# A change to a kernel

A Trainium2 kernel in raw Bass. Each change is traced through the code before it is run; then its result is given, and at the end why.

## The inputs

From the reference program:

~~~python
D_MODEL = 1024
BATCH = 1
SEQ = 256
DEPTH = 1
GRID_W = 64
CTX_LEN = 256
N_BRANCH = 3
D_BR = D_MODEL // 2
HY_ORDER = 2
HY_BANDS = 16
HY_POS_DIM = 1 + 2 * HY_BANDS
HY_FILTER_HID = 64
HY_DECAY_SLOW = 3.07
HY_DECAY_FAST = 15.35
FN_GROUPS = 4
FN_GROUP_W = D_BR // FN_GROUPS
ML_HEADS = 4
ML_HD = D_BR // ML_HEADS
ML_CHUNK = 128
ML_FGATE_LO = 3.0
ML_FGATE_HI = 6.0
P_HY = 3 * D_BR
P_FN = D_BR
P_ML = 4 * D_BR
P_MLG = 4 * ML_HEADS
P_GATE = N_BRANCH * D_MODEL
OFF_FN = P_HY
OFF_ML = OFF_FN + P_FN
OFF_MLG = OFF_ML + P_ML
OFF_GATE = OFF_MLG + P_MLG
P_TOT = OFF_GATE + P_GATE
MOE_GROUPS = 4
MOE_PER_GROUP = 4
MOE_EXPERTS = MOE_GROUPS * MOE_PER_GROUP
MOE_TOPK = 2
EXPERT_HID = D_MODEL // 4
EPS = 1e-6
DEPTH_2 = 2
HEAD_DIM = 64
D_MIX = D_MODEL
A_HEADS = (3 * D_MIX) // (8 * HEAD_DIM)
A_WIDTH = A_HEADS * HEAD_DIM
IDX_HEADS = 4
IDX_DIM = HEAD_DIM
DSA_TOPK_MAX = 256
B_HEADS = D_MIX // (4 * HEAD_DIM)
B_QK_DIM = HEAD_DIM // 2
B_WIDTH = B_HEADS * HEAD_DIM
def setup_inputs(seed=0):
    out = dict(first_inputs(seed))
    for name, value in second_inputs(seed + 1).items():
        if name != "x":
            out[name + "_2"] = value
    return out
def setup_inputs(seed=0):
    import zlib
    import numpy as np
    out = dict(_drawn_inputs(seed))
    spreads = {}
    factors = {'norm1_w': 3.059,
     'norm2_w': 5.322,
     'hy_f_freq': 3.845,
     'ml_conv_b': 8.0,
     'ml_norm_w': 5.69,
     'moe_rg_b': 8.0,
     'moe_re_b': 8.0,
     'diff_lambda_2': 3.7,
     'diff_subln_2': 8.0,
     'g_attn_2': 6.464,
     'g_ffn_2': 5.451,
     'g_final_2': 5.578}
    for name, (base, spread) in spreads.items():
        noise = np.random.default_rng([zlib.crc32(name.encode()), seed]).standard_normal(out[name].shape)
        drawn = base * np.exp(spread * noise) if base else spread * noise
        out[name] = __import__('jax').numpy.asarray(drawn.astype(out[name].dtype))
    for name, factor in factors.items():
        out[name] = (out[name] * factor).astype(out[name].dtype)
    return out
~~~

## The kernel

This version passes the check below. Parts that the changes do not touch are left out, as marked.

~~~python
import math
from contextlib import ExitStack
import concourse.bass as bass
import numpy as np
from concourse import mybir
F32 = mybir.dt.float32
I32 = mybir.dt.int32
ALU = mybir.AluOpType
ACT = mybir.ActivationFunctionType
AX = mybir.AxisListType
P = 128
T = 256
NT = T // P
D = 1024
KD = D // P
DBR = D // 2
# ... lines 17 to 27 left out
A_H, B_H, C_H, HD = 6, 4, 6, 64
# ... lines 29 to 37 left out
NS = 3
SLOT = 6144
CONST = {}
# ... lines 41 to 44 left out
    CONST[_n] = (_at, _w)
    _at += _w
NTABLE = _at
NCONST = NTABLE
# ... lines 49 to 66 left out
    for name, src, at, n in COLS:
# ... lines 68 to 91 left out
def shape_constants():
    blob = np.zeros((P, NTABLE), np.float32)
# ... lines 94 to 96 left out
    def rows(a):
# ... lines 98 to 134 left out
PASSES = ("q", "k", "kc", "v", "vc", "o", "vh", "x1", "x2", "fn")
# ... lines 136 to 141 left out
NROW = 2 * NA - 4
SUMMED_AT = 128
C_AT = {"c_ctx": 0, "c": 6, "c_2": 26}
MERGE_ORDER = (2, 1, 0)
QUAD = 4608
def unit_order():
# ... lines 148 to 155 left out
    rest = [("merge", j) for j in range(6)] + [("out1", j) for j in range(2)]
    return loads + rest, releases + rest
LOADS, RELEASES = unit_order()
STAGES = ([("moe1", 12 * G1, 1), ("in2_0", 6, 0), ("ada2", 1, 0), ("out2_0", 2, 0)]
          + NCH * [("ada2", 1, 0), ("ff", 1, 0)] + [("in2_1", 6, 0), ("out2_1", 2, 0), ("moe2", 35 * E2, 1)])
SUMS_BEFORE = {}
ADA_GROUP = {3: 0, 7: 1, NCH - 1: 2}
def half_done(sem, p, half):
    name = PASSES[p]
# ... lines 165 to 171 stand in the diff
def moe_steps(name):
    return [(j, c, w) for j in range(MOE_JOBS[name]) for c, w in enumerate(MOE_WIDTHS[name])]
def unit_plan():
    plan, n, wide = {}, 0, 0
    used, full, cfull = [0] * NCELL, [0] * NS, [0] * NCELL
    order = {unit: i + 1 for i, unit in enumerate(RELEASES)}
    at, quads = [0] * (NS * SLOT // 512), [0] * 4
    for name, j in LOADS:
        if name in ("merge", "out1"):
            s = wide % NS
            wide, full[s] = wide + 1, full[s] + 1
            span, count = range(12 * s, 12 * s + 12), full[s]
        else:
            s = min(range(4), key=lambda i: at[9 * i])
            quads[s] += 1
            span, count = range(9 * s, 9 * s + 9), quads[s]
        plan.setdefault(name, {})[j] = (s, max(at[i] for i in span), count)
        for i in span:
# ... lines 190 to 196 stand in the diff
        n += 1
        used[cell], cfull[cell] = n, cfull[cell] + 1
        return entry
    summed = {}
# ... lines 201 to 216 stand in the diff
        entries = []
        for j in range(count):
            s, j0 = wide % NS, len(plan.get(name, ((),))[0])
            entries.append((s, max(used[3 * s:3 * s + 3]), full[s] + 1))
            wide, full[s] = wide + 1, full[s] + 1
# ... lines 222 to 225 left out
            else:
                n += 1
                used[3 * s:3 * s + 3] = [n] * 3
        plan[name] = (plan.get(name, ((),))[0] + tuple(entries),)
    return plan
PLAN = unit_plan()
# ... lines 232 to 249 left out
R_AS, R_AR = 6144, 12288
R_MG, R_MA, R_MT, R_YA, R_HE, R_SE, R_ST, R_YE, R_IOTA, R_MW, R_YB, R_ROW = 0, 2048, 4096, 6144, 8192, 9728, 9920, 10944, 11968, 12096, 12288, 14400
# ... lines 252 to 255 left out
TURN_BANK = {"index": 4, "B": 4, "A0": 2, "A1": 7, "A2": 2, "C0": 2, "C1": 2, "C2": 2}
def turned_count(l, name):
    return len(TURNS) * l + list(TURNS).index(name) + 1
JOBS = [(br, h0, n, qb) for br, h0, n in (("B", 0, 4), ("B", 4, 4), ("A", 0, 4), ("A", 4, 2), ("C", 0, 4), ("C", 4, 2))
# ... lines 260 to 266 left out
TRS = ("x1", "ctx", "x2", "a0", "f0", "a1", "f1")
PAIRS, TILE = {4: (0, 2, 1, 3), 2: (0, 1)}, {4: 1, 2: 2}
LAM_INIT = [0.8 - 0.6 * math.exp(-0.3 * l) for l in range(2)]
def build(nc, A, blob_in, out):
    with ExitStack() as ctx:
        def sb(name, shape, dt=F32):
            return ctx.enter_context(nc.sbuf_tensor(name, shape, dt))
        sems = {}
        def sem(name):
            if name not in sems:
                sems[name] = ctx.enter_context(nc.semaphore(name))
            return sems[name]
        ring = sb("ring", [P, NS, SLOT])
        blob = sb("blob", [P, NCONST])
# ... lines 281 to 284 left out
        late = sb("late", [P, 2 * D])
        grow = sb("grow", [P, 2, D])
        arena = sb("arena", [P, ARENA])
        rowv = sb("rowv", [P, 2 * DBR])
# ... lines 289 to 312 left out
        dn = sb("dn", [P, 16])
# ... lines 314 to 338 left out
        h_flat = hT[:, :, :].rearrange("p k n -> p (k n)")
# ... lines 340 to 353 left out
        macc = late[:, :].rearrange("p (k n) -> p k n", k=KD)
        sgm = rowv[:, :].rearrange("p (i m n) -> p i m n", i=2, m=2)
        h3 = region(R_H3, NT, 2, 2, DBR)
        srow = region(R_SQ, 2 * DBR)
        xn2 = xn[:, :].rearrange("p (b n) -> p b n", b=NT)
        hTc = late[:, :].rearrange("p (k n) -> p k n", k=KD)
        all_ps = ps[:, :, :].rearrange("p b n -> p (b n)")
        full = [sem(f"slot{s}_full") for s in range(NS)]
# ... lines 362 to 372 stand in the diff
        one_head = [rowv[:, :].rearrange("p (h n) -> p h n", h=4), late[:, 0:D].rearrange("p (h n) -> p h n", h=4)]
        def pq(b, o, ri):
            at_ = R_PQ[b, o] + ri * DBR
            return arena[:, at_:at_ + DBR]
        def sq(b, o, ri):
            at_ = R_SQ + o * 2048 + b * 1024 + ri * DBR
            return arena[:, at_:at_ + DBR]
        rows_of = {name: nc.dram_tensor(f"rows_{name}", ((MOE_JOBS[name] - 1) * CAP, D), F32).ap() for name in MOE_JOBS}
# ... lines 381 to 387 stand in the diff
            def enter(entry):
                s, free, _ = entry
                if free:
                    sp.wait_ge(used, free)
                return s
            def columns(s, src, width, of=ring, ready=full):
                dst = of[:, s, 0:KD * width].rearrange("p (k n) -> p k n", k=KD)
                for a, b in ((0, 3), (3, 6), (6, 8)):
                    sp.dma_start(dst[:, a:b, :], src[a * P:b * P, :].rearrange("(k p) n -> p k n", p=P)).then_inc(ready[s], 16)
            def chunk(s, wg, wu, wd):
                for i, w in enumerate((wg, wu)):
                    sp.dma_start(ring[:, s, i * 2048:(i + 1) * 2048].rearrange("p (k n) -> p k n", k=KD),
                                 w.rearrange("(k p) n -> p k n", p=P)).then_inc(full[s], 16)
                sp.dma_start(ring[:, s, 4096:SLOT].rearrange("p (k n) -> p k n", k=2),
                             wd.rearrange("(k p) n -> p k n", p=P)).then_inc(full[s], 16)
            def straight(name, j):
                if (name, j) in SUMS_BEFORE:
                    sp.wait_ge(sem("ada_sum"), len(SUMMED) + SUMS_BEFORE[name, j])
# ... lines 406 to 426 left out
            def gate_and_branch(s, j):
                k, half = MERGE_ORDER[j // 2], j % 2
                src = A["w_in"][0, :, GATE0 + (2 * k + half) * 512:GATE0 + (2 * k + half + 1) * 512]
                dst = ring[:, s, 0:4096].rearrange("p (k n) -> p k n", k=KD)
                for a in (0, 4):
                    sp.dma_start(dst[:, a:a + 4, :],
                                 src[a * P:(a + 4) * P, :].rearrange("(k p) n -> p k n", p=P)).then_inc(full[s], 16)
                sp.dma_start(ring[:, s, 4096:SLOT].rearrange("p (k n) -> p k n", k=NBR),
                             A["w_branch"][0, k, :, half * 512:(half + 1) * 512].rearrange("(k p) n -> p k n", p=P)
# ... lines 436 to 438 left out
            done = {}
            g1, u1, d1 = A["moe_w_gate"][0], A["moe_w_up"][0], A["moe_w_down"][0]
            g2, u2, d2 = A["w_exp_gate_2"][0], A["w_exp_up_2"][0], A["w_exp_down_2"][0]
            def gate_up_cell(name, step, k):
# ... lines 443 to 451 stand in the diff
                    else:
                        sp.dma_start(dst, w2[job, rows, base:base + width]).then_inc(cell_full[cell], 16)
            def down_cell(name, step, m):
# ... lines 455 to 468 stand in the diff
                    if step < len(steps):
                        for k in range(KD):
                            gate_up_cell(name, step, k)
                    if step:
                        for m in range(steps[step - 1][2] // 256):
                            down_cell(name, step - 1, m)
            moe_cells("moe1")
            for name, n, _ in STAGES[1:-1]:
# ... lines 477 to 479 left out
            moe_cells("moe2")
            for b in range(NT):
                sp.wait_ge(sem("y_final"), b + 1)
                sp.dma_start(out[0, b * P:(b + 1) * P, :], xn2[:, b, :]).then_inc(sem("stored"), 16)
            sp.wait_ge(sem("stored"), 16 * NT)
# ... lines 485 to 491 stand in the diff
            pool.dma_start(rowv[:, :], A["b_in"][0, ML0 + 2 * DBR:MLG0].partition_broadcast(P)).then_inc(sem("rows_in"), 16)
            pool.dma_start(mlnw[:, :], A["ml_norm_w"][0].partition_broadcast(P)).then_inc(sem("rows_in"), 16)
            pool.dma_start(rb1[:, 0:4], A["moe_rg_b"][0].partition_broadcast(P)).then_inc(sem("rows_in"), 16)
            pool.dma_start(rb1[:, 4:20], A["moe_re_b"][0].partition_broadcast(P)).then_inc(sem("rows_in"), 16)
            pool.dma_start(rw[:, :, 0:4], A["moe_rg_w"][0].rearrange("(k p) n -> p k n", p=P)).then_inc(sem("rows_in"), 16)
            pool.dma_start(rw[:, :, 4:20], A["moe_re_w"][0].rearrange("(k p) n -> p k n", p=P)).then_inc(sem("rows_in"), 16)
            pool.dma_start(subln[:, :, :].rearrange("p a b -> p (a b)"),
                           A["diff_subln_2"].rearrange("a b -> (a b)").partition_broadcast(P)).then_inc(sem("rows_in"), 16)
            pool.dma_start(posi[:, :], A["positions_2"][0].rearrange("(b p) -> p b", p=P), allow_slow_non_contiguous=True).then_inc(sem("rows_in"), 16)
            pool.wait_ge(sem("hy_u"), 3)
            pool.dma_start(lamr[:, :, :, :].rearrange("p a b c -> p (a b c)"),
                           A["diff_lambda_2"].rearrange("a b c -> (a b c)").partition_broadcast(P)).then_inc(sem("rows_in"), 16)
            for name in ("moe1", "moe2"):
                for r0 in range(0, MOE_JOBS[name] * CAP, T):
# ... lines 506 to 513 stand in the diff
                pool.wait_ge(sem("flag"), i + 1)
                over = pool.value_load(flags[P - 1:P, i:i + 1], min_val=0, max_val=1)
                with pool.If(over > 0):
                    pool.drain()
                with pool.Else():
                    pool.wait_ge(sem(f"{name}_index"), 1)
                    pool.wait_ge(sem(f"{name}_sorted"), 16 * n_filled[name])
                    for t_ in range(picked[name]):
                        for b in range(NT):
                            pool.indirect_dma_start(sorted_of[name][:, :],
# ... lines 524 to 532 stand in the diff
                    for t_ in range(picked[name]):
                        for b in range(NT):
                            dst = region((R_YA, R_YB)[t_], NT, D)[:, b, :]
                            pool.indirect_dma_start(dst, None, rows_of[name][:, :],
# ... lines 537 to 540 left out
        def _(pe):
            mm = nc.tensor.matmul
            def busy(n, bank, at=0):
                for _ in range(n):
                    mm(ps[:, bank, at:at + T], const("ones"), blob[:, 0:T], start=True, stop=True)
            def unit(entry):
                s, _, n = entry
# ... lines 548 to 557 left out
            def ada_columns(g):
                pe.wait_ge(sem("strip_in"), STRIPS_1 + g + 1)
                rows = region(R_AR, 512)
# ... lines 561 to 570 left out
            def strip_rows(i):
# ... lines 572 to 574 left out
                s, _, n = PLAN[name][0][u]
# ... lines 576 to 578 left out
                at, rows = (0, 32) if i < 4 else (C_AT["c" if name == "ada0" else "c_2"] - (i - 4), NROW)
# ... lines 580 to 584 left out
                last.then_inc(sem("strip_mm") if i < 4 or i == LAST_STRIP else used, 1)
            def strip_columns(i):
                name, u = ADA_UNITS[i]
                s = PLAN[name][0][u][0]
                if i in SUMMED:
                    pe.wait_ge(sem("ada_sum"), SUMMED.index(i) + 1)
# ... lines 591 to 600 left out
                for m in range(4):
                    if i == LAST_STRIP:
                        dst = ps[:, 3, o + m:o + m + 4 * NROW - 3:4]
                    else:
                        dst = ps[:, 3, o + n * m:o + n * m + n]
                    last = mm(dst, quads[:, s, 4096 + m * P:4096 + (m + 1) * P], w, start=True, stop=True)
                last.then_inc(used, 1)
# ... lines 608 to 635 left out
            def turn(name, bank=4, fill=(0, 0), spare=0):
                i = TRS.index(name)
                for b in range(NT):
                    busy(fill[b], spare)
                    pe.wait_ge(sem("normed"), NT * i + b + 1)
# ... lines 641 to 645 left out
            def hT_part(name, k):
                if k % 2 == 0:
                    pe.wait_ge(sem("hT_low" if k < KD // 2 else "hT_high"), 2 * TRS.index(name) + 1 + (k % 4) // 2)
# ... lines 649 to 676 left out
            def done_sem(p, last):
                if PASSES[p] in ("k", "v"):
                    last.then_inc(sem("half_mm"), 1)
                else:
                    last.then_inc(used, 1)
            def piece(p, i):
                s, _, n = entries[IN1_UNIT[PASSES[p]]]
# ... lines 684 to 725 left out
            def gate_rows_in():
                pe.wait_ge(sem("rows_in"), 16 * N_ROWS_IN)
# ... lines 728 to 734 left out
            def gates_apart():
                pe.wait_ge(sem("ml_ready"), 2)
                pe.wait_ge(sem("rows_in"), 16 * N_ROWS_IN)
# ... lines 738 to 858 left out
            def branch_of(n):
# ... lines 860 to 870 left out
                if n % 2:
                    last.then_inc(used, 1)
# ... lines 873 to 949 left out
            def out_proj(name, src, ready=None):
                slots_ = [0, 0]
                for b in range(NT):
                    for half, entry in enumerate(PLAN[name][0]):
# ... lines 954 to 960 left out
                        if b:
                            last.then_inc(used, 1)
                    if b == 0:
                        last.then_inc(sem("first_rows_mm"), 1)
            def chunk_mm(s, n, first, last_, src=hT, cols=T, base=4, group=None):
# ... lines 966 to 988 left out
                m_.then_inc(used, 1)
            def moe_mm(name, i):
# ... lines 991 to 993 left out
                he, actT, actT8 = region(R_HE, 2, KD, CAP), region(R_MT, 2, 4, T), region(R_MT, 8, T)
                per_e = 4 if name == "moe1" else 1
# ... lines 996 to 1002 left out
                pe.wait_ge(sem("flag"), i + 1)
                over = pe.value_load(flags[P - 1:P, i:i + 1], min_val=0, max_val=1)
                def gate_up(k, entry, n, blocks, src, base, count):
                    cell = entry[0]
# ... lines 1007 to 1013 stand in the diff
                    last.then_inc(used, 1)
                def down(m, entry, rows, blocks, bank, opens, closes, count):
                    cell = entry[0]
                    pe.wait_ge(cell_full[cell], count)
                    for r in range(2):
                        o = (2 * m + r) * 32
# ... lines 1020 to 1038 stand in the diff
                            last = nc.tensor.transpose(ps[0:CAP, x0 + 2, b * P:(b + 1) * P], sel[:, b, :], ident)
                    if name == "moe1" and j == 0:
                        pe.wait_ge(sem("weighted"), 1)
                    for t_ in range(NB if name == "moe1" else 0):
# ... lines 1043 to 1052 left out
                def small():
                    gather(0, 3)
                    gathered = 1
                    for s in range(len(steps) + 1):
# ... lines 1057 to 1062 left out
                        job, c, width = steps[s] if s < len(steps) else (jobs, 0, 0)
# ... lines 1064 to 1135 left out
            def router(name, i):
                for r in range(2):
                    pe.wait_ge(sem("hT_high" if r else "hT_low"), 2 * TRS.index(name) + 2)
# ... lines 1139 to 1153 left out
            for l in range(2):
# ... lines 1155 to 1159 left out
                def project(j, b, ks):
# ... lines 1161 to 1171 left out
                    if ks[-1] == KD - 1:
                        if b:
                            last.then_inc(used, 1)
                        else:
                            last.then_inc(sem("projected"), 1)
                whole, first, second = range(KD), range(KD // 2), range(KD // 2, KD)
# ... lines 1178 to 1197 left out
                def scores(j):
# ... lines 1199 to 1202 left out
                    for k in range(n):
# ... lines 1204 to 1206 left out
                        else:
                            i, tile = PAIRS[n][k], TILE[n] * k
                            h = h0 + i
                            rows = slice(64 * (h % 2), 64 * (h % 2) + 64)
# ... lines 1211 to 1345 left out
                        pe.wait_ge(sem("yT_late"), l + 1)
                out_proj(f"out2_{l}", hT, rows_turned)
                turn(f"f{l}", fill=(0, 6))
                if l == 0:
# ... lines 1350 to 1356 stand in the diff
            moe_mm("moe2", 1)
        @block.scalar
        def _(act):
            ac = nc.scalar.activation
            def sqrt_of(i, width, src, dst):
                act.wait_ge(sem("ms"), i)
                ac(dst, src, ACT.Sqrt).then_inc(sem("std"), 1)
            def row_std(src, b, at, scale=1.0):
                ac(region(R_MA, D), src[:, b, :], ACT.Square, scale=scale, accum_out=st[:, at + b:at + b + 1])
                act.drain()
                ac(st[:, at + 2 + b:at + 3 + b], st[:, at + b:at + b + 1], ACT.Sqrt, scale=1.0 / D, bias=const("eps")
# ... lines 1368 to 1376 left out
            act.dma_start(colv[:, :], A["columns"][:, :]).then_inc(sem("cols_in"), 16)
            act.dma_start(blob[:, 0:NEARLY], blob_in[:, 0:NEARLY]).then_inc(sem("ident_in"), 16)
            act.dma_start(h_flat[0:64, 0:NFILT], A["filter"][:, :]).then_inc(sem("filter_in"), 16)
            act.dma_start(x[:, :, :], A["x"][0].rearrange("(b p) d -> p b d", p=P)).then_inc(sem("x_in"), 16)
            act.dma_start(fw3, A["hy_f_w3"][0]).then_inc(sem("w3_in"), 16)
            act.dma_start(late[:, :].rearrange("p (b d) -> p b d", b=NT),
                          A["ctx"][0].rearrange("(b p) d -> p b d", p=P)).then_inc(sem("ctx_in"), 16)
            act.dma_start(blob[:, NEARLY:NFILTER], blob_in[:, NEARLY:NFILTER]).then_inc(sem("spectra_tables_in"), 16)
# ... lines 1385 to 1402 left out
            act.wait_ge(sem("filter_a"), 1)
            ac(fb, fa, ACT.Sin).then_inc(sem("filter_h"), 1)
            strip_in(0)
            sqrt_of(1, 2, st[:, 0:2], std)
# ... lines 1407 to 1413 stand in the diff
            for b in range(NT):
                ac(region(R_EXP + 2048 * b, 2048), region(R_DEC, 2048), ACT.Exp, scale=const("tneg")[:, b:b + 1]).then_inc(sem("decay"), 1)
            strip_in(2)
            strip_in(3)
            act.wait_ge(sem("gains"), 1)
            turned(1, hT, ga, mod)
            targets = {"q": (z[:, ZQ:ZQ + 4], 16), "k": (z[:, ZK:ZK + 4], 20), "kc": (kc, 20), "vh": (z[:, 0:4], 0),
                       "x1": (z[:, 4:8], 4), "x2": (z[:, 8:12], 8), "fn": (z[:, ZFN:ZFN + 4], 12)}
            def z_in(name, half):
                p = PASSES.index(name)
                act.wait_ge(*half_done(sem, p, half))
                dst, b0 = targets[name]
# ... lines 1426 to 1516 left out
            def moe_silu(name, i):
# ... lines 1518 to 1529 left out
                def small():
                    he_in(0, 3)
                    for s in range(len(steps) + 1):
                        a0, x0 = 3 * (s % 2), 3 * ((s + 1) % 2)
                        if s < len(steps):
                            job, c, width = steps[s]
                            if c == final and job + 1 < jobs:
                                he_in(job + 1, x0)
                            act.wait_ge(used, gu[s][-1][3])
                            for t_ in range(NB):
                                if s:
                                    act.wait_ge(sem(f"{name}_act"), NB * (s - 1) + t_ + 1)
                                ac(sg[:, t_, 0:width // 4], ps[:, a0 + t_, 0:width // 4], ACT.Silu).then_inc(sem(f"{name}_silu"), 1)
                        if s and steps[s - 1][1] == final:
                            j = steps[s - 1][0]
                            act.wait_ge(used, dn[s - 1][-1][3])
# ... lines 1546 to 1551 left out
                            if j < jobs - 1:
                                act.wait_ge(sem(f"{name}_ye"), 2 * (j + 1))
                                act.dma_start(rows_of[name][j * CAP:(j + 1) * CAP, :], ye[0:CAP, :]).then_inc(sem(f"{name}_stored"), 16)
                def large_silu(rounds, s):
                    act.wait_ge(used, rounds * units + gu[s][-1][3])
# ... lines 1557 to 1560 left out
                def large_rows(rounds, s):
                    act.wait_ge(used, rounds * units + dn[s][-1][3])
# ... lines 1563 to 1587 left out
            act.wait_ge(sem("rows_in"), 16 * N_ROWS_IN)
# ... lines 1589 to 1597 left out
            for l in range(2):
# ... lines 1599 to 1601 left out
                def project_in(j, b):
                    c, w = IN2_COLS[j]
                    if b:
                        act.wait_ge(used, USED[f"in2_{l}"][j])
# ... lines 1606 to 1608 left out
                def heads_in(name):
                    i0, i1 = TURNS[name]
                    act.wait_ge(sem("fm_mm"), turned_count(l, name))
                    at = TURN_BANK[name] * 512
                    ac(region(R_FM, NFM * T)[:, i0 * T:i1 * T], all_ps[:, at:at + (i1 - i0) * T], ACT.Copy).then_inc(sem("fm_in"), 1)
                def exps(j):
                    _, _, n, qb = JOBS[j]
# ... lines 1616 to 1621 left out
                def probs_in(j):
# ... lines 1623 to 1625 left out
                    dst, src_ = pt[:, 0:heads * 2 * P], all_ps[:, 3072:3072 + heads * 2 * P]
                    if qb == 0:
                        dst, src_ = (t.rearrange("p (h s n) -> p h s n", s=2, n=P)[:, :, 0, :] for t in (dst, src_))
                    ac(dst, src_, ACT.Copy).then_inc(sem("pt_in"), 1)
# ... lines 1630 to 1679 left out
                def rows_in(n, ks, bank):
# ... lines 1681 to 1703 left out
        def _(dve):
# ... lines 1705 to 1720 left out
            def ada_sum(name, u):
                s, _, n = PLAN[name][0][u]
# ... lines 1723 to 1739 left out
            v.memset(dn[:, :], 0.0).then_inc(sem("act_ready"), 2)
            def rstd(i, src):
# ... lines 1742 to 1744 left out
                v.tensor_scalar(st[:, 0:2], st[:, 0:2], 1.0 / D, EPS, ALU.mult, ALU.add).then_inc(sem("ms"), 1)
# ... lines 1746 to 1748 left out
            def norm_rows(i, src):
                rstd(i, src)
                for b in range(NT):
                    v.tensor_scalar(xn2[:, b, :], src[:, b, :], st[:, 4 + b:5 + b], None, ALU.mult).then_inc(sem("normed"), 1)
# ... lines 1753 to 1760 left out
            def block_rows(count, b):
# ... lines 1762 to 1764 left out
                v.tensor_scalar(xn2[:, b, :], x[:, b, :], st[:, 4 + b:5 + b], None, ALU.mult).then_inc(sem("normed"), 1)
# ... lines 1766 to 1776 left out
            v.tensor_scalar(st[:, 0:2], st[:, 0:2], 1.0 / D, EPS, ALU.mult, ALU.add).then_inc(sem("ms"), 1)
# ... lines 1778 to 1781 left out
            for b in range(NT):
                v.tensor_scalar(xn2[:, b, :], x[:, b, :], st[:, 4 + b:5 + b], None, ALU.mult).then_inc(sem("normed"), 1)
# ... lines 1784 to 1831 left out
            def v_in(name, b):
# ... lines 1833 to 1835 left out
                v.tensor_tensor(v1[:, sb0 + b, :, 0:P], ps[:, b, :].rearrange("p (h n) -> p h n", h=NH),
                                rowv[:, 0:DBR].rearrange("p (h n) -> p h n", h=NH), ALU.add).then_inc(sem("vo_in"), 1)
            def o_in(b):
                dve.wait_ge(*half_done(sem, PASSES.index("o"), b))
                v.tensor_tensor(og[:, b, :], ps[:, b, :], rowv[:, DBR:2 * DBR], ALU.add).then_inc(sem("vo_in"), 1)
# ... lines 1841 to 1880 left out
            dve.wait_ge(sem("rows_in"), 16 * N_ROWS_IN)
# ... lines 1882 to 1925 left out
            dve.wait_ge(sem("rows_in"), 16 * N_ROWS_IN)
# ... lines 1927 to 1958 left out
            for j in range(8):
# ... lines 1960 to 1972 left out
                if j in (3, 5, 7):
                    fence()
                    conv_hy(j - 3, j - 2, (j + 11) // 2)
                    if j == 5:
                        v.memset(dn[:, 12:13], 0.0).then_inc(sem("hy_u"), 1)
            head_out(7)
            dve.wait_ge(used, USED["ada1"][NA - 1])
# ... lines 1980 to 2005 left out
            def merge(n):
                half = (n // 2) % 2
                dve.wait_ge(sem("mg_sig"), n + 1)
                if n % 2:
                    dve.wait_ge(used, USED["merge"][n // 2])
# ... lines 2011 to 2066 left out
            v.tensor_copy(grow[:, :, :].rearrange("p a n -> p (a n)"), all_ps[:, 2048:4096]).then_inc(sem("gaterow_in"), 1)
            merge(8)
            dve.wait_ge(sem("rows_in"), 16 * (N_ROWS_IN + 1))
# ... lines 2070 to 2092 left out
            def gate_rows(a):
# ... lines 2094 to 2098 left out
                v.tensor_copy(grow[:, :, :].rearrange("p a n -> p (a n)"), all_ps[:, 2048:4096]).then_inc(sem("gaterow_in"), 1)
# ... lines 2100 to 2104 left out
            def out_add(stage, i, count):
                dve.wait_ge(sem("first_rows_mm"), i)
                add_gated(0, 0, D, all_ps[:, 0:D], 0).then_inc(sem("block_in"), 1)
                block_rows(count, 0)
                for half in range(2):
                    dve.wait_ge(used, USED[stage][half])
# ... lines 2111 to 2181 left out
            def weights2():
                dve.wait_ge(sem("rt_exp"), 2)
                top2_weights(E2, None, comb[:, :, 0:E2])
                v.memset(dn[:, 12:13], 0.0).then_inc(sem("weighted"), 1)
# ... lines 2186 to 2191 left out
            def moe_act(name, i, between, ahead):
# ... lines 2193 to 2201 left out
                v.tensor_scalar(flags[:, i:i + 1], rt[:, 0, 64:65], float(CAP), None, ALU.is_gt).then_inc(sem("flag"), 1)
# ... lines 2203 to 2217 left out
                def he_in(j, x0):
# ... lines 2219 to 2227 left out
                    v.memset(dn[:, 4:5], 0.0).then_inc(sem(f"{name}_he"), 1)
# ... lines 2229 to 2231 left out
                def index():
                    if name == "moe1":
                        hot = [msk[:, :, 0:jobs]]
                    else:
                        hot = [rt[:, :, 48:48 + jobs], rt[:, :, 56:56 + jobs]]
                    v.tensor_scalar(w_all[:, 0, 0:jobs], iota[:, 0:jobs], float(CAP), -float(CAP) - 1.0, ALU.mult, ALU.add)
                    fence()
                    v.tensor_tensor(pos[:, :, 0:jobs], slots[:, :, 0:jobs],
                                    bc(w_all[:, 0, 0:jobs].unsqueeze(1), P, NT, jobs), ALU.add)
                    fence()
                    for t_, h in enumerate(hot):
                        for b in range(NT):
                            v.tensor_tensor_reduce(w_all[:, 1, 0:jobs], h[:, b, 0:jobs], pos[:, b, 0:jobs], 1.0, 0.0,
                                                   ALU.mult, ALU.add, rowx[:, 2 * t_ + b:2 * t_ + b + 1])
                            fence()
                    v.tensor_copy(rowj[:, 0:NT * len(hot)], rowx[:, 0:NT * len(hot)])
                    fence()
                    for t_, h in enumerate(hot):
                        for b in range(NT):
                            v.tensor_tensor_reduce(w_all[:, 1, 0:jobs - 1], h[:, b, 0:jobs - 1], pos[:, b, 0:jobs - 1], 1.0, 0.0,
                                                   ALU.mult, ALU.add, rowx[:, 2 * t_ + b:2 * t_ + b + 1])
                            v.tensor_scalar(roww[:, 2 * t_ + b:2 * t_ + b + 1], h[:, b, jobs - 1:jobs], -1.0, 1.0, ALU.mult, ALU.add)
                            fence()
                            if name == "moe2":
                                v.tensor_tensor(roww[:, 2 * t_ + b:2 * t_ + b + 1], roww[:, 2 * t_ + b:2 * t_ + b + 1],
                                                rt[:, b, 35 + t_:36 + t_], ALU.mult)
                    n = NT * len(hot)
                    v.tensor_copy(rowi[:, 0:n], rowx[:, 0:n]).then_inc(sem(f"{name}_index"), 1)
                    fence()
                def small():
                    he_in(0, 3)
                    index()
                    for s in range(len(steps) + 1):
                        a0, x0 = 3 * (s % 2), 3 * ((s + 1) % 2)
                        if s < len(steps):
                            job, c, width = steps[s]
# ... lines 2268 to 2282 left out
                        if s and steps[s - 1][1] == final:
                            dve.wait_ge(used, down_[s - 1][-1][3])
# ... lines 2285 to 2308 left out
                def rows_in():
# ... lines 2310 to 2337 left out
                def large():
# ... lines 2339 to 2358 left out
                    for b in range(NT):
                        add_gated(b, 0, D, ya[:, b, :], 1).then_inc(sem("block_in"), 1)
                        between(b)
                with dve.If(over > 0):
                    large()
                with dve.Else():
                    small()
                fence()
            def first_scaled(b):
                fence()
                v.tensor_tensor(xn2[:, b, :], x[:, b, :], late[:, 0:D], ALU.mult)
                dve.wait_ge(sem("row_std"), 3 + 2 * b)
                v.reciprocal(st[:, 4 + b:5 + b], st[:, 2 + b:3 + b]).then_inc(sem("row_scaled"), 1)
                fence()
            def last_scaled(b):
                fence()
                v.tensor_tensor(xn2[:, b, :], x[:, b, :], late[:, D:2 * D], ALU.mult)
# ... lines 2376 to 2378 left out
                dve.wait_ge(sem("row_std"), 13 + b)
                v.reciprocal(st[:, 4 + b:5 + b], st[:, 2 + b:3 + b])
                fence()
                v.tensor_scalar(xn2[:, b, :], xn2[:, b, :], st[:, 4 + b:5 + b], None, ALU.mult).then_inc(sem("y_final"), 1)
# ... lines 2383 to 2389 stand in the diff
            moe_act("moe1", 0, first_scaled, second_mod)
            for b in range(NT):
                v.tensor_scalar(x[:, b, :], xn2[:, b, :], st[:, 4 + b:5 + b], None, ALU.mult)
                dve.wait_ge(sem("row_std"), 4 + 2 * b)
                v.reciprocal(st[:, 12 + b:13 + b], st[:, 10 + b:11 + b])
                fence()
                v.tensor_scalar(xn2[:, b, :], x[:, b, :], st[:, 12 + b:13 + b], None, ALU.mult).then_inc(sem("normed"), 1)
            for l in range(2):
# ... lines 2398 to 2400 left out
                def rotate(units, off, heads, w, half, f):
                    dve.wait_ge(sem("pj_in"), 12 * l + 2 * units)
                    rows = pj[:, :, off:off + heads * w].rearrange("p b (h n) -> p b h n", n=w)
                    x1, x2 = rows[:, :, :, 0:half], rows[:, :, :, half:2 * half]
# ... lines 2405 to 2411 left out
                    v.tensor_tensor(x2, t_[2], t_[3], ALU.add).then_inc(sem("roped"), 1)
# ... lines 2413 to 2456 left out
                def gate_part_in(i):
                    dve.wait_ge(sem("gaterow_mm"), 2 + 4 * l + i)
                    v.tensor_copy(grow[:, i // 2, (i % 2) * 512:(i % 2 + 1) * 512], ps[:, 2, :]).then_inc(sem("gaterow_in"), 1)
# ... lines 2460 to 2492 left out
                def outputs_in(j):
# ... lines 2494 to 2500 left out
                    dst = xn2[:, qb, c:c + heads * HD].rearrange("p (h n) -> p h n", n=HD)
# ... lines 2502 to 2588 left out
                if l == 0:
# ... lines 2590 to 2598 left out
                    add_gated(0, 0, D, all_ps[:, 2048:2048 + D], 1).then_inc(sem("block_in"), 1)
                    dve.wait_ge(used, USED["ff"][NCH - 1])
                    add_gated(1, 0, D, all_ps[:, 2048 + D:4096], 1).then_inc(sem("block_in"), 1)
# ... lines 2602 to 2631 left out
~~~

## The check

Each version is built for the chip and then run in the instruction-level simulator with its race detector on. The run must end, and the outputs must be finite and agree with the reference within bounds. A version can fail by a data race, a semaphore race, a deadlock, NaN or inf, wrong values, a read of memory that it has not written, or a refusal by the build. The simulator fills memory that was never written with NaN and refuses most reads of bytes that still belong to an earlier tile. The race detector takes semaphore waits and drains, with what follows from them, as order. Queue order serves between TensorE's matmuls and transposes, except in the row-tile case below; on another engine it does not order a compute instruction's write after an earlier compute instruction's read, whatever the distance. It also counts as data races, when nothing orders them, two engines on one PSUM bank and 32-partition quadrant, reads included; two matmuls from different row tiles of one tiling mode into one bank and quadrant; and two Pool instructions in which different Q7 cores both read or both write the same 16 partitions, the cores being counted from each operand's start partition. A wait on an engine's compute instruction covers its earlier compute instructions. Most reads of SBUF or PSUM bytes last written under another tensor's name are refused, padding included.

## Change 1, to the kernel above

~~~diff
--- before.py
+++ after.py
@@ -165,7 +165,7 @@
     if half and name not in ("k", "v"):
         return sem("units_used"), USED["in1"][IN1_UNIT[name]]
     return sem("half_mm"), sum(1 + (PASSES[i] in ("k", "v")) for i in range(p)) + 1 + half
-NCELL, CELL = 9, NS * SLOT // 9
+NRING, NCELL, CELL = 9, 12, NS * SLOT // 9
 CAP, NB = 96, 3
 MOE_WIDTHS = {"moe1": (4 * E1H,), "moe2": (1024, 1024, 768)}
 MOE_JOBS = {"moe1": G1, "moe2": E2}
@@ -190,7 +190,7 @@
             at[i] = order[name, j]
     plan = {name: (tuple(units[j] for j in sorted(units)),) for name, units in plan.items()}
     n = len(RELEASES)
-    used = [max(at[4 * c:4 * c + 4]) for c in range(NCELL)]
+    used = [max(at[4 * c:4 * c + 4]) for c in range(NRING)] + [order["out1", 0]] * (NCELL - NRING)
     def narrow(cell):
         nonlocal n
         entry = (cell, used[cell], cfull[cell] + 1, n + 1)
@@ -201,16 +201,18 @@
     for name, count, body in STAGES:
         if body:
             steps = moe_steps(name)
-            first, at, gu, dn = 3 * (wide % NS), 0, [], []
+            first, at, gu, dn = 0, 0, [], []
+            turn = [(3 * (wide % NS) + c) % NRING for c in range(NRING)]
+            turn = turn[0:3] + [NRING, NRING + 1] + turn[3:] + [NRING + 2]
             for s in range(len(steps) + 1):
                 if name == "moe2" and s and (s - 1) % 3 == 0:
                     first, at = (first + KD) % NCELL if s == 1 else first, 0
                 if s < len(steps):
-                    gu.append([narrow((first + at + k) % NCELL) for k in range(KD)])
+                    gu.append([narrow(turn[(first + at + k) % NCELL]) for k in range(KD)])
                     at += KD
                 if s:
                     m = steps[s - 1][2] // 256
-                    dn.append([narrow((first + at + k) % NCELL) for k in range(m)])
+                    dn.append([narrow(turn[(first + at + k) % NCELL]) for k in range(m)])
                     at += m
             plan[name] = (gu, dn)
             continue
@@ -362,11 +364,17 @@
         quad_full = [sem(f"quad{s}_full") for s in range(4)]
         quads = ring[:, :, :].rearrange("p s n -> p (s n)").rearrange("p (s n) -> p s n", s=4)
         cell_full = [sem(f"cell{c}_full") for c in range(NCELL)]
-        cells = ring[:, :, :].rearrange("p s n -> p (s n)").rearrange("p (c n) -> p c n", c=NCELL)
+        in_ring = ring[:, :, :].rearrange("p s n -> p (s n)").rearrange("p (c i n) -> p c i n", c=NRING, i=2)
+        def table_half(name):
+            o, _ = CONST[name]
+            return blob[:, o:o + D]
+        spare = ((table_half("cs"), table_half("ict")), (table_half("cl"), table_half("from")), (rowv[:, :], grow[:, 0, :]))
+        def half_cell(cell, i):
+            return in_ring[:, cell, i, :] if cell < NRING else spare[cell - NRING][i]
         DMA2 = 32
         used = sem("units_used")
         DMA3 = 48
-        N_ROWS_IN = 10
+        N_ROWS_IN = 11
         scores_of = region(R_ST, T)
         def sm_of(j):
             return region(SM_AT[SM_CELL[j]], 4, T)
@@ -381,7 +389,8 @@
         picked = {"moe1": 1, "moe2": 2}
         sorted_of = {name: nc.dram_tensor(f"sorted_{name}", (MOE_JOBS[name] * CAP, D), F32).ap() for name in MOE_JOBS}
         n_filled = {name: -(-MOE_JOBS[name] * CAP // T) for name in MOE_JOBS}
-        fetch = [blob[0:CAP, CONST[name][0]:CONST[name][0] + D] for name in ("cs", "ict")]
+        fetch = [h_flat[0:CAP, i * D:(i + 1) * D] for i in range(2)]
+        by_products = {"moe1": 2, "moe2": 1}
         block = ctx.enter_context(nc.Block())
         @block.sync
         def _(sp):
@@ -443,9 +452,11 @@
                 job, c, width = moe_steps(name)[step]
                 cell, free, _, _ = PLAN[name][0][step][k]
                 sp.wait_ge(used, free)
+                if cell == NCELL - 1:
+                    sp.wait_ge(sem("normed"), NT * TRS.index("x2" if name == "moe1" else "f1") + NT)
                 rows, base = slice(k * P, (k + 1) * P), 1024 * c
                 for i, (w1, w2) in enumerate(((g1, g2), (u1, u2))):
-                    dst = cells[:, cell, i * width:(i + 1) * width]
+                    dst = half_cell(cell, i)[:, 0:width]
                     if name == "moe1":
                         sp.dma_start(dst.rearrange("p (e n) -> p e n", e=4),
                                      w1[4 * job:4 * job + 4, rows, :].rearrange("e p n -> p e n")).then_inc(cell_full[cell], 16)
@@ -455,14 +466,15 @@
                 job, c, width = moe_steps(name)[step]
                 cell, free, _, _ = PLAN[name][1][step][m]
                 sp.wait_ge(used, free)
-                dst = cells[:, cell, :].rearrange("p (r n) -> p r n", r=2)
+                if cell == NCELL - 1:
+                    sp.wait_ge(sem("normed"), NT * TRS.index("x2" if name == "moe1" else "f1") + NT)
                 base = 1024 * c
                 for r in range(2):
                     if name == "moe1":
                         src = d1[4 * job + m, r * P:(r + 1) * P, :]
                     else:
                         src = d2[job, base + (2 * m + r) * P:base + (2 * m + r + 1) * P, :]
-                    sp.dma_start(dst[:, r, :], src).then_inc(cell_full[cell], 16)
+                    sp.dma_start(half_cell(cell, r), src).then_inc(cell_full[cell], 16)
             def moe_cells(name):
                 steps = moe_steps(name)
                 for step in range(len(steps) + 1):
@@ -485,7 +497,7 @@
         @block.gpsimd
         def _(pool):
             pool.dma_start(region(R_DEC, 2048), A["hy_decay"][0].rearrange("o d c -> (o d c)").partition_broadcast(P)
-                           ).then_inc(sem("decay_in"), 16)
+                           ).then_inc(sem("rows_in"), 16)
             pool.wait_ge(sem("half_mm"), 2)
             pool.dma_start(blob[:, NFILTER:NCONST], blob_in[:, NFILTER:NCONST]).then_inc(sem("rows_in"), 16)
             pool.dma_start(wmlg[:, :, :].rearrange("p k n -> p (k n)"), A["gate_columns"][:, :]).then_inc(sem("rows_in"), 16)
@@ -506,8 +518,8 @@
                     r1 = min(r0 + T, MOE_JOBS[name] * CAP)
                     pool.dma_start(sorted_of[name][r0:r1, :], A["x"][0, 0:r1 - r0, :]).then_inc(sem(f"{name}_sorted"), 16)
             pool.wait_ge(sem("turned"), 6)
-            pool.dma_start(late[:, 0:D], A["norm_f_w"].partition_broadcast(P)).then_inc(sem("late_in"), 16)
-            pool.dma_start(late[:, D:2 * D], A["g_final_2"].partition_broadcast(P)).then_inc(sem("late_in"), 16)
+            pool.dma_start(late[:, 0:D], A["norm_f_w"].partition_broadcast(P)).then_inc(sem("rows_in"), 16)
+            pool.dma_start(late[:, D:2 * D], A["g_final_2"].partition_broadcast(P)).then_inc(sem("rows_in"), 16)
             pool.wait_ge(sem("router_mm"), 1)
             pool.dma_start(rw[:, :, 0:E2], A["w_router_2"][0].rearrange("(k p) n -> p k n", p=P)).then_inc(sem("rows_in"), 16)
             for i, name in enumerate(("moe1", "moe2")):
@@ -524,9 +536,9 @@
                                                     bass.IndirectOffsetOnAxis(ap=rowj[:, 2 * t_ + b:2 * t_ + b + 1], axis=0),
                                                     xn2[:, b, :], None).then_inc(sem(f"{name}_sorted"), 16)
                     pool.wait_ge(sem(f"{name}_sorted"), 16 * (n_filled[name] + NT * picked[name]))
-                    for j in range(1, MOE_JOBS[name]):
-                        if j >= 2:
-                            pool.wait_ge(sem(f"{name}_fetched"), 16 * (j - 1))
+                    for j in range(by_products[name], MOE_JOBS[name]):
+                        if j > by_products[name]:
+                            pool.wait_ge(sem(f"{name}_fetched"), 16 * (j - by_products[name]))
                             pool.wait_ge(sem(f"{name}_gathered"), j - 1)
                         pool.dma_start(fetch[j % 2], sorted_of[name][j * CAP:(j + 1) * CAP, :]).then_inc(sem(f"{name}_fetched"), 16)
                     pool.wait_ge(sem(f"{name}_stored"), 16 * (MOE_JOBS[name] - 1))
@@ -1007,7 +1019,7 @@
                     pe.wait_ge(cell_full[cell], count)
                     for t_ in range(blocks):
                         for j in range(2):
-                            w = cells[:, cell, 4 * j * n:4 * (j + 1) * n].rearrange("p (b q c) -> p q b c", q=4, c=32)
+                            w = half_cell(cell, j)[:, 0:4 * n].rearrange("p (b q c) -> p q b c", q=4, c=32)
                             for q in range(4):
                                 last = mm(ps[32 * q:32 * q + 32, base + t_, j * n:(j + 1) * n], src[:, k, 32 * t_:32 * t_ + 32],
                                           w[:, q], start=k == 0 and j == 0, stop=k == KD - 1 and j == 1)
@@ -1020,19 +1032,20 @@
                         for t_ in range(blocks):
                             for q in range(4):
                                 last = mm(ps[32 * q:32 * q + 32, bank + t_ // 2, (t_ % 2) * 256:(t_ % 2 + 1) * 256],
-                                          rows[:, t_, o:o + 32], cells[:, cell, r * D + q * 256:r * D + (q + 1) * 256],
+                                          rows[:, t_, o:o + 32], half_cell(cell, r)[:, q * 256:(q + 1) * 256],
                                           start=opens and r == 0 and t_ % 2 == 0,
                                           stop=closes and r == 1 and (t_ % 2 == 1 or t_ == blocks - 1))
                     last.then_inc(used, 1)
                 def gather(j, x0):
                     pe.wait_ge(sem(f"{name}_sel"), j + 1)
-                    if j:
-                        pe.wait_ge(sem(f"{name}_fetched"), 16 * j)
+                    fetched = j - by_products[name] + 1
+                    if fetched > 0:
+                        pe.wait_ge(sem(f"{name}_fetched"), 16 * fetched)
                     for k in range(KD):
                         dst = ps[:, x0 + k // 4, (k % 4) * CAP:(k % 4 + 1) * CAP]
-                        if j:
+                        if fetched > 0:
                             last = nc.tensor.transpose(dst, fetch[j % 2][:, k * P:(k + 1) * P], ident[0:CAP, 0:CAP])
-                        for b in range(NT if j == 0 else 0):
+                        for b in range(NT if fetched <= 0 else 0):
                             last = mm(dst, xn2[:, b, k * P:(k + 1) * P], sel[:, b, :], start=b == 0, stop=b == NT - 1)
                     if j == jobs - 1:
                         for b in range(NT):
@@ -1350,7 +1363,7 @@
                     for c, entry in enumerate(PLAN["ff"][0]):
                         s = unit(entry)
                         chunk_mm(s, 2 * c + 2, c == 0, c == NCH - 1, group=ADA_GROUP.get(c))
-            pe.wait_ge(sem("rows_in"), 16 * (N_ROWS_IN + 2))
+            pe.wait_ge(sem("rows_in"), 16 * (N_ROWS_IN + 4))
             busy(2, 0)
             router("f1", 1)
             busy(6, 0)
@@ -1407,7 +1420,7 @@
             act.wait_ge(sem("filter_a"), 2)
             ac(fc, fa, ACT.Sin).then_inc(sem("filter_h"), 1)
             strip_in(1)
-            act.wait_ge(sem("decay_in"), 16)
+            act.wait_ge(sem("rows_in"), 16)
             act.wait_ge(sem("ident_in"), 16)
             ac(region(R_DEC, 2048), region(R_DEC, 2048), ACT.Abs)
             act.drain()
@@ -2383,7 +2396,7 @@
             out_add("out1", 1, 1)
             norm_columns(3, hT, ga[:, 8:16], mod[:, 24:32])
             router1()
-            dve.wait_ge(sem("late_in"), 32)
+            dve.wait_ge(sem("rows_in"), 16 * (N_ROWS_IN + 3))
             def second_mod():
                 ada_first(1, "ga0")
                 ada_rest(1, "gf0")
~~~

### Trace

1. The diff in order.
- `NRING, NCELL = 9, 12`: three more weight cells.
- `used` in `unit_plan`: cells 9 to 11 start free at `order["out1", 0]`.
- `turn`: cell order becomes three ring cells, 9, 10, six ring cells, 11.
- `half_cell` and `spare`: cells 9 and 10 lie in four 1024-column pieces of `blob`; cell 11 lies in `rowv` and `grow[:, 0, :]`.
- `N_ROWS_IN` goes from 10 to 11.
- `fetch` moves from `blob` to `h_flat`; `by_products` is new.
- SP's cell loads use `half_cell` and add a `normed` wait for cell 11.
- The decay DMA moves from `decay_in` to `rows_in`; both `late` DMAs move from `late_in` to `rows_in`.
- The Pool fetch loop starts at `by_products[name]`.
- PE `gate_up` and `down` read `half_cell`; `gather` uses `fetched`.
- PE waits for `N_ROWS_IN + 4`, ACT for `rows_in` 16, DVE for `16 * (N_ROWS_IN + 3)`.

2. Cell order. For moe1 the width is 1024 if `E1H` is 256, giving 8 + 4 = 12 cells a step, as `12 * G1` in `STAGES` says. Step 0 takes positions 0-7. Trip s=1 takes 8-11 and 0-3 for gate/up of step 1, then 4-7 for down of step 0. Position 0 waits for the release of gate/up k=0 of step 0, which PE has already queued ahead. A middle trip and the last down repeat the same 12. No load waits for a later consumer.

3. moe2. Its widths give down counts 4, 4, 3. At s=1, `first` becomes 8 and `at` 0: gate/up takes 8-11 and 0-3, down 4-7. At s=2 `at` starts at 12 and lands on the same positions. At s=3 it starts at 24 and ends at 35, matching `35 * E2`; at s=4 `at` resets to 0. Each entry carries its own free count and fill count, so skipping one position costs nothing. The numbering closes this.

4. Shapes. `half_cell` for a ring cell gives 1024 columns, since 3 * 6144 / 9 = 2048 and `i=2`. For width 768 the halves are no longer packed at 768, but SP writes `[:, 0:width]` of half i and PE reads `half_cell(cell, j)[:, 0:4 * n]`; with n = width / 4 these agree. Down writes half r and reads `q * 256`. They agree. `rowv` is 2 * DBR = 1024 wide and `grow[:, 0, :]` is D = 1024. The widths of `cl` and `from` are in lines left out.

5. Are the bytes of cell 11 still needed? `rowv` serves the v/o biases, `sgm` and `one_head[0]`; `grow[:, 0]` serves `add_gated(..., 0)` in `out_add`. SP waits for `normed` at NT * 2 + 2 = 6 for moe1, raised by DVE after the second block's normalisation of `x2`. DVE's `block_rows` for a block follows its `add_gated`. In moe2 the target is 2 * 6 + 2 = 14, after layer 1. The added wait closes it for the printed users. Cells 9 and 10 rest on `order["out1", 0]`; the last table readers are not printed.

6. `fetch` in `h_flat`: two pieces of 1024 make 2048 columns, exactly KD * T, on 96 partitions. Pool writes them only after `{name}_index`, which DVE raises after the router result, and only in its `Else`. The small path gathers from `xn2` or `fetch`, not from `hT`. For moe1 (4 jobs if `G1` is 4) j=2 goes to `fetch[0]` and j=3 waits `fetched` 16 and `gathered` 2 before writing `fetch[1]`. PE computes `fetched` = 1 and 2 for jobs 2 and 3, while jobs 0 and 1 multiply `xn2` by `sel`. For moe2 the numbers equal the old ones. Consistent.

7. Counting `rows_in`. The DMAs are decay (1), blob, wmlg, rowv, mlnw, two rb1, two rw, subln and posi (11), lamr (12), two late (13, 14), rw for layer 2 (15). `N_ROWS_IN` = 11, +1 for lamr, +3 for late, +4 for the new rw. The totals are right. Whether each wait can be met by other DMAs is a separate matter.

8. ACT's `wait_ge(sem("rows_in"), 16)`: can the blob DMA fill the count? Pool holds it behind `half_mm` 2, which by `half_done` is the first half of pass k. PE's passes read `hT`, which ACT's `turned(1, hT, ga, mod)` helps to write, and that call stands after this ACT wait. So the second DMA follows the wait, as far as the printed lines show. At this threshold only decay's sixteen increments count.

9. DVE's wait for 16 * 12 (lamr): can late DMAs fill it? They wait for `turned` 6, the third transposed pair, `x2`. DVE normalises `x2` in `out_add("out1", 1, 1)`, after `merge(8)` and that wait. The late increments therefore follow it. The waits at 16 * 11 on DVE precede `hy_u` 3, which gates lamr; ACT's own is not traceable fully.

10. DVE's new wait, 16 * 14 = 224: can DMA 15 fill it? Pool's lines run: two late DMAs, `pool.wait_ge(sem("router_mm"), 1)`, then `pool.dma_start(rw[:, :, 0:E2], ...).then_inc(sem("rows_in"), 16)`. Pool does not wait for the late DMAs to land before it issues the `rw` load. DVE's lines run `router1()` and then `dve.wait_ge(sem("rows_in"), 16 * (N_ROWS_IN + 3))`. `router_mm` is PE's signal that the first router has read `rw`, and PE reaches it from `hT`, before the MoE that needs DVE's `flag`. No printed line puts DVE's wait in front of the Pool issue.

11. With real numbers: 12 DMAs have landed, 192. The first late DMA lands, 208. Increments of the new `rw` DMA then come in before the last ones of the second late one do, 224. DVE passes while `late[:, D:2 * D]` may still be arriving. On completion order the Trainium skill's DMA page says that nothing orders DMAs across the 16 engines, and that two DMAs in flight on one semaphore can satisfy a threshold meant for the earlier one. Queue order on Pool does not help. Before the change `late_in` had only its own two DMAs, and 32 needed both.

12. Could something earlier order them? It would help if `router_mm` 1 depended on DVE having passed this wait, but `moe_act`, which produces `flag`, comes after it, and the router precedes `flag`. The data harm would be `first_scaled` reading `late`, much later, so values would probably stay right. The ambiguous wait itself remains on every schedule: increments of DMA 15 are unordered with the DVE wait.

13. PE's final wait, 16 * 15, needs all DMAs and is exact.

14. Weighing: cell planning, halves and fetch counts hold where printed. The merged semaphore does not: the wait for 224 can be met by increments of the layer-2 `rw` load. The forecast is that the race detector stops on this semaphore race, at the end of the first router and before any MoE result.

Verdict before the run: it fails with a semaphore race (chance of passing: 10 in 100).

### Result

The version failed with a semaphore race.

~~~text
SemaphoreRace: DVE (I-23167) waits for semaphore $124 rows_in >= 224, which can be met by Pool (I-1414) (incremented it to 208), Pool (I-1415) (incremented it to 224) and also by Pool (I-1415) (incremented it to 224), Pool (I-1417) (incremented it to 240): on hardware the wait may pass after either.
~~~

## Trying a fix

Steps 10 and 11 found it: I-1414 and I-1415 are the `late` loads, I-1417 the layer-2 `rw` load. Repair: Pool waits for 224 before issuing I-1417, ordering its increments after those DVE counts, keeping the merged semaphore. No other printed wait shows this slip.

~~~diff
--- before.py
+++ after.py
@@ -521,4 +521,5 @@
             pool.dma_start(late[:, 0:D], A["norm_f_w"].partition_broadcast(P)).then_inc(sem("rows_in"), 16)
             pool.dma_start(late[:, D:2 * D], A["g_final_2"].partition_broadcast(P)).then_inc(sem("rows_in"), 16)
+            pool.wait_ge(sem("rows_in"), 16 * (N_ROWS_IN + 3))
             pool.wait_ge(sem("router_mm"), 1)
             pool.dma_start(rw[:, :, 0:E2], A["w_router_2"][0].rearrange("(k p) n -> p k n", p=P)).then_inc(sem("rows_in"), 16)
~~~

With the new wait, the `rw` load cannot raise `rows_in` until all fourteen earlier loads have landed, so DVE's 224 has one meaning. Pool waits only for loads it has already issued, so no cycle arises, and no semaphore is added. The remaining risk is a fault hidden so far: the last readers of the tables under cells 9 and 10, or a left-out writer of `grow` during moe1. A pass is more likely than not. Chance of passing: 72 in 100.

The patched version passed the check.

The run confirms that the added Pool wait removes the reported race and that no second fault hid behind it in the simulator; the patched version was not run on a chip. It cures the fault: the `rw` load cannot count until both `late` loads have landed. It gives up the overlap of the `rw` load with those two. Keeping `late_in` for the `late` loads alone would be another place to mend.

## Why change 1 failed

A threshold names a set of DMAs only if no other DMA on that semaphore can add to it before those have landed. The Trainium skill's DMA page gives the ground: nothing orders DMAs across the 16 engines, and two in flight on one semaphore can fill a threshold meant for the earlier one.

On a chip the wait may pass with part of `late` missing. The printed reads follow the MoE work, so stale data is unlikely.

The trace in hindsight. The forecast was right, and steps 10 and 11 decided it. Step 9's order of the 16 * 11 waits before `hy_u` 3, step 8's order of ACT's wait before the second DMA, and step 5's last readers of the tables under cells 9 and 10 rested partly on left-out lines. The pass of the patched version shows that the checker accepts those orders in the simulator. Step 12's remark that values would probably stay right was not tested.

To carry over. When DMAs are moved onto a shared semaphore, list every DMA that can be issued before each wait passes, and check that the threshold needs all of them, or that each one it does not count is ordered after those it counts, as the added Pool wait orders the `rw` load. Without such an order an intermediate total proves nothing about which ones landed.
